# A change to a kernel

A Trainium2 kernel in Tile. Each change is traced through the code before it is run; then its result is given, and at the end why.

## The inputs

From the reference program:

~~~python
D_MODEL = 1024
BATCH = 1
SEQ = 2048
DEPTH = 1
HEAD_DIM = 64
MIX_WIDTH = D_MODEL
ATTN_HEADS = 6
ATTN_KV_HEADS = 2
ATTN_GROUP = ATTN_HEADS // ATTN_KV_HEADS
ATTN_WIDTH = ATTN_HEADS * HEAD_DIM
ATTN_KV_WIDTH = ATTN_KV_HEADS * HEAD_DIM
WINDOW = 128
BLOCK_Q = 128
N_BUCKETS = 32
MAX_EXACT = N_BUCKETS // 2
MAX_DISTANCE = WINDOW
RWKV_HEADS = 6
RWKV_HEAD_DIM = 64
RWKV_WIDTH = RWKV_HEADS * RWKV_HEAD_DIM
D_DECAY_LORA = 32
D_AAA_LORA = 32
D_MV_LORA = 16
D_GATE_LORA = 64
RWKV_SHIFT_COLS = 3 * RWKV_WIDTH + D_DECAY_LORA + D_AAA_LORA + D_GATE_LORA
MEM_TOKENS = 256
MEM_HEADS = 4
MEM_WIDTH = MIX_WIDTH - ATTN_WIDTH - RWKV_WIDTH
IN_BASE = ATTN_WIDTH + 2 * ATTN_KV_WIDTH + RWKV_SHIFT_COLS + MEM_WIDTH
D_FF = 2816
CONV_WIDTH = 3
EPS = 1e-6
GN_EPS = 64e-5
L2_EPS = 1e-12
kernel_name = "hybrid_swa_rwkv7_memory_convffn"
~~~

The reference program's inputs, by name, type and shape:

~~~text
x: float32 [1, 2048, 1024]
mem: float32 [1, 256, 1024]
rel_bias: float32 [32, 6]
mix_norm_g: float32 [1, 1024]
w_in: float32 [1, 1024, 2176]
w_in_vres: float32 [0, 1024, 16]
attn_q_norm: float32 [1, 64]
attn_k_norm: float32 [1, 64]
attn_sinks: float32 [1, 6]
rwkv_mu: float32 [1, 1280]
rwkv_mu_vres: float32 [0, 16]
rwkv_w0: float32 [1, 384]
rwkv_w2: float32 [1, 32, 384]
rwkv_a0: float32 [1, 384]
rwkv_a2: float32 [1, 32, 384]
rwkv_v0: float32 [0, 384]
rwkv_v2: float32 [0, 16, 384]
rwkv_g2: float32 [1, 64, 384]
rwkv_k_k: float32 [1, 384]
rwkv_k_a: float32 [1, 384]
rwkv_r_k: float32 [1, 6, 64]
rwkv_ln_w: float32 [1, 384]
rwkv_ln_b: float32 [1, 384]
mem_norm_g: float32 [1, 1024]
w_mem_kv: float32 [1, 1024, 512]
mem_q_norm: float32 [1, 64]
mem_k_norm: float32 [1, 64]
w_out: float32 [1, 1024, 1024]
ffn_norm_g: float32 [1, 1024]
w_up: float32 [1, 1024, 5632]
conv_w: float32 [1, 3, 5632]
conv_b: float32 [1, 5632]
w_down: float32 [1, 2816, 1024]
~~~

## The kernel

This version passes the check below. Parts that the changes do not touch are left out, as marked.

~~~python
import heapq
import math
import re
from contextlib import ExitStack, contextmanager
import numpy as np
import concourse.bass as bass
from concourse import mybir
F32 = mybir.dt.float32
F32R = mybir.dt.float32r
I32 = mybir.dt.int32
AF = mybir.ActivationFunctionType
ALU = mybir.AluOpType
AX = mybir.AxisListType
PSUM = bass.MemoryType.PSUM
P = 128
SEQ = 2048
D = 1024
KC = D // P
NT = SEQ // P
BLK = 512
NB = SEQ // BLK
TPB = BLK // P
# ... lines 23 to 44 left out
class View:
# ... lines 46 to 49 left out
    def __getitem__(self, idx):
        idx = idx if isinstance(idx, tuple) else (idx,)
        shape, box = [], []
        for d, n in enumerate(self.shape):
            i = idx[d] if d < len(idx) else slice(None)
            if isinstance(i, slice):
# ... lines 56 to 61 left out
    def rearrange(self, pat, **kw):
        lhs, rhs = ([g.strip("()").split() for g in re.findall(r"\([^)]*\)|\S+", s)] for s in pat.split("->"))
        size = dict(kw)
        for g, n in zip(lhs, self.shape):
            free = [x for x in g if x not in size]
            for x in free:
                size[x] = n // math.prod(size[y] for y in g if y != x)
        return self._to(("rearrange", (pat,), kw), [math.prod(size[x] for x in g) for g in rhs])
    def bitcast(self, dt):
        return self._to(("bitcast", (dt,), {}), self.shape, dt=dt)
    def unsqueeze(self, i):
        return self._to(("unsqueeze", (i,), {}), self.shape[:i] + (1,) + self.shape[i:])
    def broadcast_to(self, shape):
        return self._to(("broadcast_to", (shape,), {}), shape)
    def ap(self, off, pattern):
        return self._to(("ap", (off, pattern), {}), [n for _, n in pattern])
# ... lines 78 to 84 left out
        self.pool, self.shape, self.dt, self.name, self.tag, self.bufs = pool, shape, dt, name, tag, bufs
# ... lines 86 to 92 left out
    def __init__(self, name, bufs, space=None, side=None):
        self.name, self.bufs, self.space, self.side = name, bufs, space, side
        self.rings, self.users, self.obj = {}, [], None
    def tile(self, shape, dt, name, tag=None, bufs=None):
        t = Tile_(self, shape, dt, name, tag, bufs or self.bufs)
        return View(t, (), shape, tuple((0, n) for n in shape), dt)
class Op:
    __slots__ = ("eng", "fn", "a", "k", "dur", "lat", "deps", "succ", "n", "ready", "start", "end", "low", "level", "order", "head", "boost")
class Recorder:
# ... lines 102 to 111 left out
    def pool(self, name, bufs, space=None, side=None):
# ... lines 113 to 131 left out
    def add(self, eng, fn, a, k):
# ... lines 133 to 137 left out
        for v, w in [(v, False) for v in ins] + [(v, True) for v in outs]:
            t = v.t
            o.deps.add(t.pool.op)
# ... lines 141 to 144 left out
            for p, b, pw in t.log:
                if (w or pw) and p is not o and all(x0 < y1 and y0 < x1 for (x0, x1), (y0, y1) in zip(b, box)):
                    o.deps.add(p)
# ... lines 148 to 294 left out
class Engine_:
    def __init__(self, rec, name):
        self.rec, self.name = rec, name
    def __getattr__(self, fn):
        return lambda *a, **k: self.rec.add(self.name, fn, a, k)
# ... lines 300 to 315 left out
def cost(eng, fn, a, k):
# ... lines 317 to 338 left out
    if eng == "gpsimd":
        if k.get("op") == ALU.pow:
# ... lines 341 to 347 left out
class K:
# ... lines 349 to 351 left out
    def consts(self):
        nc, tc, a = self.nc, self.tc, self.a
        p = self.rec.pool("const", 1)
        self.cp = p
        c = p.tile([P, CSTW], F32, name="cst")
        nc.sync.dma_start(out=c[:, 0:P], in_=a["cst"][:, 0:P])
        nc.sync.dma_start(out=c[:, P:], in_=a["cst"][:, P:])
        self.c = {n: c[:, o:o + w] for n, (o, w) in CST.items()}
        pp = p.tile([P, PPW], F32, name="pp")
        nc.sync.dma_start(out=pp, in_=a["pp"])
        self.pp = {n: pp[:, o:o + w] for n, (o, w) in PPC.items()}
        self.ident = self.c["ident"]
        self.mh = self.cp.tile([P, 10], F32, name="mh")
        nc.vector.memset(self.mh, -0.5)
        self.one = self.cp.tile([P, 1], F32, name="one")
        nc.vector.memset(self.one, 1.0)
    def bcast(self, tile, vec, n):
        self.nc.sync.dma_start(out=tile, in_=bass.AP(vec.tensor, 0, [[0, P], [1, n]]))
    def setup(self, p, r):
        nc, a = self.nc, self.a
        v = nc.vector
        self.lnw = p.tile([P, 384], F32, name="lnw")
        self.bcast(self.lnw, a["rwkv_ln_w"], 384)
        self.lnb = p.tile([P, 384], F32, name="lnb")
        self.bcast(self.lnb, a["rwkv_ln_b"], 384)
        self.sink = p.tile([P, 6], F32, name="sink")
        self.bcast(self.sink, a["attn_sinks"], 6)
        self.w2 = p.tile([98, 384], F32R, name="w2")
        self.a2 = p.tile([96, 384], F32R, name="a2")
        self.g2 = [p.tile([P, 384], F32R, name=f"g2{n}") for n in "hl"]
        sel = self.c["sel"]
        for dst, src, n in ((self.w2, a["w2p"], 98), (self.a2, a["a2p"], 96)):
            raw, hi, lo = [r.tile([P, 384], F32R if k else F32, name="uv", bufs=4)[0:n] for k in range(3)]
            nc.sync.dma_start(out=raw, in_=src)
            self.split_in(raw, hi, lo)
            nc.vector.tensor_scalar(out=raw, in0=hi.bitcast(F32), scalar1=sel[0:n, 0:1], scalar2=None, op0=ALU.mult)
            nc.vector.scalar_tensor_tensor(out=dst, in0=lo.bitcast(F32), scalar=sel[0:n, 1:2], in1=raw,
                                           op0=ALU.mult, op1=ALU.add)
        raw = r.tile([P, 384], F32, name="uv", bufs=4)
        nc.sync.dma_start(out=raw, in_=a["g2p"])
        self.split_in(raw, *self.g2)
        pp = self.pp
        self.nkk = p.tile([P, 3], F32, name="nkk")
        v.tensor_scalar(out=self.nkk, in0=pp["k_k"], scalar1=-1.0, scalar2=None, op0=ALU.mult)
        self.hka = p.tile([P, 3], F32, name="hka")
        v.tensor_scalar(out=self.hka, in0=pp["k_a"], scalar1=0.5, scalar2=None, op0=ALU.mult)
        self.oka = p.tile([P, 3], F32, name="oka")
        v.tensor_scalar(out=self.oka, in0=pp["k_a"], scalar1=-0.5, scalar2=1.0, op0=ALU.mult, op1=ALU.add)
        self.ha0 = p.tile([P, 3], F32, name="ha0")
        v.tensor_scalar(out=self.ha0, in0=pp["a0"], scalar1=0.5, scalar2=None, op0=ALU.mult)
        self.ga = p.tile([P, 1], F32, name="ga")
        v.scalar_tensor_tensor(out=self.ga, in0=pp["gq"], scalar=0.125, in1=pp["gk"], op0=ALU.mult, op1=ALU.mult)
        self.gm = p.tile([P, 1], F32, name="gm")
        v.scalar_tensor_tensor(out=self.gm, in0=pp["gmq"], scalar=0.125, in1=pp["gmk"], op0=ALU.mult, op1=ALU.mult)
        self.om = p.tile([P, 10], F32, name="om")
        v.tensor_scalar(out=self.om, in0=pp["mu"], scalar1=-1.0, scalar2=1.0, op0=ALU.mult, op1=ALU.add)
        self.carry = [p.tile([P, 10], F32, name=f"carry{n}") for n in range(2)]
        nc.vector.memset(self.carry[0], 0.0)
        self.rsb = p.tile([P, NT, 10], F32, name="rsb")
# ... lines 411 to 417 stand in the diff
        for t in self.S + self.ND + [self.TD] + self.X:
            nc.gpsimd.memset(t, 0.0)
    def bias_table(self, ps, p):
        nc, a, ts = self.nc, self.a, p["t"]
        rb = p["x"].tile([33, 6], F32, name="rb", bufs=1)
        nc.vector.memset(rb[32:33], 1.0)
        nc.sync.dma_start(out=rb[0:32], in_=a["rel_bias"])
        oh = p["r"].tile([33, 384], F32, name="oh", tag="bkt", bufs=4)
        nc.sync.dma_start(out=oh, in_=a["oneh"])
        t = ps.tile([P, 512], F32, name="pb", tag="ip")
        nc.tensor.matmul(t[0:6, 0:384], rb, oh, start=True, stop=True)
        s = p["r"].tile([6, 384], F32, name="bs", tag="bkt", bufs=4)
        nc.vector.tensor_copy(out=s, in_=t[0:6, 0:384])
        d = self.dp.tile([6, 384], F32, name="bias_d")
        nc.sync.dma_start(out=d, in_=s)
        ex = p["r"].tile([P, P], F32, name="ex", tag="bkt", bufs=4)
        nc.sync.dma_start(out=ex, in_=a["exch"])
        yield
        for q in range(3):
            tb = p["r"].tile([P, 2, 256], F32, name="tb", tag="ar", bufs=2)
            nc.sync.dma_start(out=tb, in_=d.ap(2 * q * 384, [[1, P], [384, 2], [1, 256]]))
            t = ps.tile([P, 512], F32, name="pb2", tag="ip")
            nc.tensor.matmul(t, ex, tb.rearrange("p h k -> p (h k)"), start=True, stop=True)
            o = p["r"].tile([P, 512], F32, name="tbo", tag="ar", bufs=2)
            nc.vector.tensor_copy(out=o, in_=t)
            self.later(self.dbias[:, q * 512:(q + 1) * 512], o)
    def split_in(self, raw, hi, lo):
        self.nc.scalar.copy(out=hi, in_=raw)
        self.nc.vector.tensor_tensor(out=lo, in0=raw, in1=hi.bitcast(F32), op=ALU.subtract)
        return hi, lo
    def piece(self, wp, src, q, n=(4, 4), raw=None, pre="w"):
        if raw is None:
            raw = wp.tile([P, 512], F32, name=pre + "raw", bufs=n[0])
        self.nc.sync.dma_start(out=raw, in_=src[:, q * 512:(q + 1) * 512])
        return self.split_in(raw, *(wp.tile([P, 512], F32R, name=pre + k, bufs=n[1]) for k in ("hi", "lo")))
    def weights(self, wp, src, n=(4, 4), pre="w"):
        return [self.piece(wp, src, q, n, None, pre) for q in range(2)]
    def later(self, o, i):
        self.nc.sync.dma_start(out=o, in_=i)
    def rms(self, xt, xp, junk):
        nc = self.nc
        ss = xp.tile([P, 1], F32, name="ss", bufs=4)
        nc.scalar.activation(out=junk, in_=xt, func=AF.Square, accum_out=ss)
        nc.vector.tensor_scalar(out=ss, in0=ss, scalar1=1.0 / D, scalar2=1e-6, op0=ALU.mult, op1=ALU.add)
        rs = xp.tile([P, 1], F32, name="rs", bufs=8)
        nc.gpsimd.tensor_tensor(out=rs, in0=ss, in1=self.mh[:, 0:1], op=ALU.pow)
        return rs
    def x_rms(self, p, src):
        xt = p["x"].tile([P, D], F32, name="xt", bufs=2)
        self.nc.sync.dma_start(out=xt, in_=src)
        return self.rms(xt, p["x"], self.tp.tile([P, D], mybir.dt.bfloat16, name="vt", tag="vt", bufs=1))
    def first(self, p, ps, hh, hl):
        nc = self.nc
        g = p["r"].tile([P, 32, 32], F32, name="g0", tag="nb", bufs=1).rearrange("p a b -> p (a b)")
        self.bcast(g, self.a["mix_norm_g"], D)
        for t in range(TPB):
            xt = (p["x"].tile([P, D], F32, name="xt", bufs=2) if t < 2 else
                  p["r"].tile([P, 12, P], F32, name="x0", tag="gmk", bufs=2)
                  .rearrange("p a b -> p (a b)")[:, 0:D])
            nc.sync.dma_start(out=xt, in_=self.a["x"][t * P:(t + 1) * P])
            rs = self.rms(xt, p["x"], self.tp.tile([P, D], mybir.dt.bfloat16, name="vt", tag="vt", bufs=1))
            nc.vector.scalar_tensor_tensor(out=xt, in0=xt, scalar=rs, in1=g, op0=ALU.mult, op1=ALU.mult)
            for q in range(2):
                tp = ps.tile([P, 512], F32, name="tp", tag="ip")
                for k in range(4):
                    kc = 4 * q + k
                    nc.tensor.transpose(tp[:, k * P:(k + 1) * P], xt[:, kc * P:(kc + 1) * P], self.ident)
                k, c = slice(4 * q, 4 * q + 4), slice(t * P, (t + 1) * P)
                self.split_in(tp.rearrange("p (k t) -> p k t", k=4), hh[:, k, c], hl[:, k, c])
    def x_bcast(self, p, ps, rss):
        n = len(rss) * P
        tp = ps.tile([P, 512], F32, name="tps", tag="ip")
        for t, rs in enumerate(rss):
            self.nc.tensor.transpose(tp[:, t * P:(t + 1) * P], rs.broadcast_to([P, P]), self.ident)
        bc = p["x"].tile([P, BLK], F32, name="xb", bufs=1)[:, :n]
        self.nc.scalar.copy(out=bc, in_=tp[:, :n])
# ... lines 494 to 505 left out
    def proj(self, ps, w, hh, hl, tag):
        out = ps.tile([P, 512], F32, name="mm", tag=tag)
        with self.rec.group():
            for kc in range(KC):
                s = slice((kc % 4) * P, (kc % 4 + 1) * P)
                wh, wl = w[kc // 4]
                self.mm3(out, wh[:, s], wl[:, s], hh[:, kc], hl[:, kc], kc == 0, kc == KC - 1)
        return out
    def stats(self, ps, sq, out):
# ... lines 515 to 518 left out
        self.nc.vector.reduce_sum(out=out, in_=tp.rearrange("p (t h d) -> p t h d", t=n, h=2), axis=AX.X)
# ... lines 520 to 525 left out
    def memory(self, p, ps):
        nc, a, ts, rp = self.nc, self.a, p["t"], p["r"]
        dv, rec = nc.vector, self.rec
        rec.boost = BOOST
        hs = []
        for q in range(4):
# ... lines 532 to 540 left out
            sq = rp.tile([P, 768], F32, name="mq", tag="ar", bufs=2)[:, 0:512] if q else rp.tile([P, 512], F32, name="ma", tag="bk", bufs=1)
            nc.scalar.activation(out=sq, in_=raw.rearrange("p k t -> p (k t)"), func=AF.Square)
            if q:
                dv.tensor_tensor(out=acc, in0=acc, in1=sq, op=ALU.add)
# ... lines 545 to 547 left out
        def product(c):
# ... lines 549 to 551 left out
            for kc in range(KC):
                q, k = kc // 2, kc % 2
                s = slice((kc % 4) * P, (kc % 4 + 1) * P)
                self.mm3(o, w[kc // 4][0][:, s], w[kc // 4][1][:, s], hs[q][0][:, k], hs[q][1][:, k],
                         kc == 0, kc == KC - 1)
            return o
        os_ = [product(0), product(1)]
        st = ps.tile([P, 512], F32, name="mst", tag="ip")
        for t in range(2):
            for k in range(2):
                nc.tensor.matmul(st[:, t:t + 1], acc[:, k * 256 + t * P:k * 256 + (t + 1) * P], self.one, start=k == 0, stop=k == 1)
        r = rp.tile([P, 2], F32, name="mr", tag="mst0", bufs=1)
        dv.tensor_scalar(out=r, in0=st[:, 0:2], scalar1=1.0 / D, scalar2=1e-6, op0=ALU.mult, op1=ALU.add)
        rs = rp.tile([P, 2], F32, name="ms", tag="mst1", bufs=1)
        nc.gpsimd.tensor_tensor(out=rs, in0=r, in1=self.mh[:, 0:2], op=ALU.pow)
        bc = self.x_bcast(p, ps, [rs[:, t:t + 1] for t in range(2)])
        for c in range(4):
            o = os_[c] if c < 2 else product(c)
            if c > 1:
                vs.append(rp.tile([P, 256], F32, name="mr", tag="bkt", bufs=4))
            dv.tensor_tensor(out=km[:, c] if c < 2 else vs[-1], in0=o, in1=bc, op=ALU.mult)
        rec.boost = 0
        yield
        r2s = []
        for c in range(2):
            sq = rp.tile([P, 256], F32, name="msq", tag="ar", bufs=2)
            nc.scalar.activation(out=sq, in_=km[:, c], func=AF.Square)
            s = rp.tile([P, 2, 2], F32, name="mst", tag=f"mst{c}", bufs=1)
            self.stats(ps, sq, s)
            r2s.append(s)
            tp = ps.tile([P, 512], F32, name="tpm", tag="ip")
            for t in range(2):
                nc.tensor.transpose(tp[:, t * P:(t + 1) * P], vs[c][:, t * P:(t + 1) * P], self.ident)
            v = rp.tile([P, 256], F32, name="mv", tag="bkt", bufs=4)
            dv.tensor_copy(out=v, in_=tp[:, :256])
            self.later(self.dvm[:, :, c * P:(c + 1) * P], v.rearrange("p (t c) -> p t c", t=2))
        yield
        for c in range(2):
            bc = self.spread(p, ps, self.rstd2(p, r2s[c], 2, True, "m"), 2)
            k = km[:, c]
            dv.scalar_tensor_tensor(out=k, in0=k, scalar=self.gm, in1=bc[:, :256], op0=ALU.mult, op1=ALU.mult)
            for i, r in enumerate(self.halves(ts, k, 256)):
                self.later(self.dkm[i, c], r.bitcast(F32))
    def load_kv(self, kv):
        nc = self.nc
        self.bias = kv.tile([P, 6, 256], F32, name="bias")
        nc.sync.dma_start(out=self.bias.rearrange("p h k -> p (h k)"), in_=self.dbias)
        km = kv.tile([P, 2, 2, 2, 256], F32R, name="km")
        for r in range(2):
            nc.sync.dma_start(out=km[64 * r:64 * r + 64].bitcast(F32).rearrange("p a b c k -> p (a b c) k"),
                                in_=self.dkm.rearrange("a b (c d) k -> d (a b c) k", d=64))
        self.km = km
        self.vm = kv.tile([P, 2, 256], F32, name="vm")
        nc.sync.dma_start(out=self.vm, in_=self.dvm)
    def rstd2(self, p, sums, n, mean, sfx=""):
        nc = self.nc
        s = p["t"].tile([P, TPB, 2], F32, name="s2" + sfx, bufs=2)
        if mean:
            nc.vector.tensor_scalar(out=s[:, :n], in0=sums, scalar1=1.0 / 64, scalar2=1e-6, op0=ALU.mult, op1=ALU.add)
        else:
            nc.vector.tensor_scalar(out=s[:, :n], in0=sums, scalar1=1e-24, scalar2=None, op0=ALU.max)
        r = p["t"].tile([P, TPB, 2], F32, name="r2" + sfx, bufs=2)
# ... lines 614 to 633 stand in the diff
        nc.vector.tensor_copy(out=w[:, :n].rearrange("p t (h d) -> p t h d", h=2),
                              in_=r2[:, :n].unsqueeze(3).broadcast_to([P, n, 2, 64]))
        bc = ps.tile([P, 512], F32, name="bc", tag="ip")
        for t in range(n):
            nc.tensor.transpose(bc[:, t * P:(t + 1) * P], w[:, t], self.ident)
        return bc
    def ip(self, p, ps, side, x_done):
        nc, a, tc = self.nc, self.a, self.tc
        seq = [(b, c) for b in range(NB) for c in ORDER]
        posts = {}
        hh = p["h"].tile([P, KC, BLK], F32R, name="hh")
        hl = p["h"].tile([P, KC, BLK], F32R, name="hl")
        def x_trans(b):
            for kc in range(KC):
                xk = self.x_scale(p, a["xT"][kc * P:(kc + 1) * P, b * BLK:(b + 1) * BLK], bcs[b], self.pp["gx"][:, kc:kc + 1])
                self.split_in(xk, hh[:, kc], hl[:, kc])
        bcs, rss = {}, []
        def ahead(g, q):
            if g + 1 < len(seq):
                w.setdefault(g + 1, []).append(self.piece(p["w"], a["w_ip"][seq[g + 1][1]], q, WB))
        mem, bt = self.memory(p, ps), self.bias_table(ps, p)
        next(mem)
        self.first(p, ps, hh, hl)
        self.setup(p["p1"], p["r"])
        w = {0: self.weights(p["w"], a["w_ip"][seq[0][1]], WB)}
        n = len(ORDER)
        self.ones_row(p)
        for g, (b, c) in enumerate(seq):
            k = g % n
            if g < 9:
                next(mem if g < 2 else bt, None)
            ahead(g, 0)
            if 8 <= k < 12 and b + 1 < NB:
                t = (b + 1) * TPB + k - 8
                rss = rss * (k > 8) + [self.x_rms(p, a["x"][t * P:(t + 1) * P])]
            if k == 13 and b + 1 < NB:
                bcs[b + 1] = self.x_bcast(p, ps, rss)
            o = self.proj(ps, w.pop(g), hh, hl, "mm" if g % 2 or b == NB - 1 else "po")
            ahead(g, 1)
            for q in (g - 2, g - 1):
                if q in posts:
                    next(posts[q], None)
            posts[g] = self.post(b, c, o, p, ps)
            next(posts[g], None)
            if k == n - 1 and b + 1 < NB:
                x_trans(b + 1)
                if b + 2 == NB:
                    x_done()
            side(g)
        for q in (len(seq) - 2, len(seq) - 1, len(seq) - 1):
            next(posts[q], None)
    def halves(self, pool, x, n=BLK):
        return self.split_in(x, *(pool.tile([P, BLK], F32R, name=s, bufs=1)[:, :n] for s in ("qhi", "qlo")))
    def post(self, b, c, o, p, ps):
        nc, a, dv, ts = self.nc, self.a, self.nc.vector, p["t"]
        t0 = b * TPB
        def store(dst, i, src):
            self.later(dst[t0:t0 + TPB, :, i, :].rearrange("t p c -> p t c"),
                       src.rearrange("p (t c) -> p t c", t=TPB))
# ... lines 693 to 696 left out
        if CH_R <= c <= CH_L:
# ... lines 698 to 704 left out
            nc.scalar.copy(out=new, in_=o[:, BLK - 1:BLK])
            s = ts.tile([P, BLK], F32, name=name, bufs=2)
            dv.scalar_tensor_tensor(out=s[:, 1:], in0=o[:, 0:BLK - 1], scalar=mu, in1=r1[:, 1:], op0=ALU.mult, op1=ALU.add)
            dv.scalar_tensor_tensor(out=s[:, 0:1], in0=old, scalar=mu, in1=r1[:, 0:1], op0=ALU.mult, op1=ALU.add)
        if c == CH_L:
            nc.scalar.activation(out=s[0:32], in_=s[0:32], func=AF.Tanh)
            nc.scalar.activation(out=s[64:128], in_=s[64:128], func=AF.Tanh, scale=0.5)
            dv.tensor_scalar(out=s[64:128], in0=s[64:128], scalar1=0.5, scalar2=0.5, op0=ALU.mult, op1=ALU.add)
            hi, lo = self.halves(ts, s)
            c = slice(b * BLK, (b + 1) * BLK)
# ... lines 715 to 719 left out
            nc.scalar.copy(out=self.lo[0:32], in_=hi[32:64].bitcast(F32))
            dv.tensor_copy(out=self.lo[32:64], in_=lo[32:64].bitcast(F32))
            nc.scalar.copy(out=self.lo[64:96], in_=hi[32:64].bitcast(F32))
            return
        if CH_K <= c < CH_V:
# ... lines 725 to 736 left out
            s2 = self.rstd2(p, stat(sq), TPB, False)
            yield
            bc = self.spread(p, ps, s2, TPB)
            dv.scalar_tensor_tensor(out=s, in0=s, scalar=self.nkk[:, j:j + 1], in1=bc, op0=ALU.mult, op1=ALU.mult)
            store(self.drk, 3 + j, s)
            dv.scalar_tensor_tensor(out=th, in0=th, scalar=1.0, in1=s, op0=ALU.add, op1=ALU.mult)
# ... lines 743 to 750 left out
        elif c == CH_KA:
# ... lines 752 to 756 left out
            s2 = self.rstd2(p, stat(sq), TPB, True)
            yield
            bc = self.spread(p, ps, s2, TPB)
# ... lines 760 to 764 left out
        elif CH_V <= c < CH_L or c == CH_VA:
            if c == CH_VA:
                j = 3
                s = ts.tile([P, BLK], F32, name="sh", bufs=2)
                nc.scalar.copy(out=s, in_=o)
# ... lines 770 to 774 left out
            if j < 3:
                heads = lambda x: x.rearrange("p (t h d) -> p t h d", t=TPB, h=2)
                mean = ts.tile([P, TPB, 2], F32, name="vm", bufs=2)
                dv.reduce_sum(out=mean, in_=heads(tp), axis=AX.X)
                dv.tensor_scalar(out=mean, in0=mean, scalar1=1.0 / 64, scalar2=None, op0=ALU.mult)
                dv.tensor_tensor(out=heads(vt), in0=heads(tp), in1=mean.unsqueeze(3).broadcast_to([P, TPB, 2, 64]),
                                 op=ALU.subtract)
                bv = ts.tile([P, BLK], F32, name="sh", bufs=2)
                dv.tensor_tensor(out=bv.rearrange("p (t h d) -> p t h d", t=TPB, h=2),
                                 in0=tp.rearrange("p (t h d) -> p t h d", t=TPB, h=2),
                                 in1=self.bon[:, t0:t0 + TPB, 2 * j:2 * j + 2].unsqueeze(3).broadcast_to([P, TPB, 2, 64]),
                                 op=ALU.mult)
                bt = bv.rearrange("p (t c) -> p t c", t=TPB)
                dv.tensor_tensor(out=bt, in0=bt, op=ALU.add,
                                 in1=self.lnb[:, j * P:(j + 1) * P].unsqueeze(1).broadcast_to([P, TPB, P]))
                self.later(self.dbv[b * BLK:(b + 1) * BLK, j * P:(j + 1) * P].rearrange("(t p) c -> p t c", p=P), bt)
            else:
                nc.scalar.copy(out=vt, in_=tp)
            self.later(self.dv[b * BLK:(b + 1) * BLK, j * P:(j + 1) * P].rearrange("(t p) c -> p t c", p=P),
                       vt.rearrange("p (t c) -> p t c", t=TPB))
        else:
# ... lines 796 to 804 left out
            dv.tensor_scalar(out=sb[:, :, 2 * i:2 * i + 2], in0=stat(sq), scalar1=1.0 / 64, scalar2=1e-6,
                             op0=ALU.mult, op1=ALU.add)
            if i == 4:
                nc.gpsimd.tensor_tensor(out=sb, in0=sb,
                                        in1=self.mh[:, 0:10].unsqueeze(1).broadcast_to([P, TPB, 10]), op=ALU.pow)
    def load_a(self, i, p):
        nc, at = self.nc, p["a"]
# ... lines 812 to 829 left out
        nc, rp = self.nc, p["r"]
# ... lines 831 to 834 left out
        nc, rp = self.nc, p["r"]
# ... lines 836 to 842 left out
        nc, rp = self.nc, p["r"]
# ... lines 844 to 848 left out
    def attention(self, p, ps):
        nc, dv, at = self.nc, self.nc.vector, p["a"]
        small = lambda name, n: at.tile([P, n], F32, name=name, bufs=2)
        va = None
        for i in range(NT):
# ... lines 854 to 858 left out
            def logits(out, c, hh, ks, lo):
                for w in range(2):
                    nc.tensor.matmul(out[:, lo:], q[:, hh, c], ks(w), start=w == 0, stop=w == 1,
                                     skip_group_check=True)
            def window(hh):
                lg = at.tile([P, 3, 256], F32, name="lg", bufs=3)
                for js in ((0, 1), (2,)):
                    pl = ps.tile([P, 512], F32, name="pl", tag="ip")
                    for j in js:
                        o = pl[:, (j % 2) * 256:(j % 2 + 1) * 256]
                        logits(o, j, hh, lambda w: kt[:, lo // P:, 2 * w + hh], lo)
                        dv.scalar_tensor_tensor(out=lg[:, j, lo:], in0=o[:, lo:],
                                                scalar=self.rsb[:, i, 2 * j + hh:2 * j + hh + 1],
                                                in1=self.bias[:, j + 3 * hh, lo:], op0=ALU.mult, op1=ALU.add)
                m, nm, es, den = (small(n, 3) for n in ("m", "nm", "es", "den"))
                dv.reduce_max(out=m, in_=lg[:, :, lo:], axis=AX.X)
                sk = self.sink[:, 3 * hh:3 * hh + 3]
# ... lines 876 to 882 left out
                dv.tensor_tensor(out=den, in0=den, in1=es, op=ALU.add)
# ... lines 884 to 888 left out
            def values(hh, lg, po):
                for w in ws:
# ... lines 891 to 894 left out
                    nc.scalar.copy(out=pt[:, :384], in_=tp[:, :384])
                    nc.tensor.matmul(po[64 * hh:64 * hh + 64, :384], vts[w][:, 64 * hh:64 * hh + 64], pt[:, :384],
                                     start=w == ws[0], stop=w == 1, skip_group_check=True)
            def memory(j):
# ... lines 899 to 903 left out
                dv.reduce_max(out=mm, in_=pl.rearrange("p (h k) -> p h k", h=2), axis=AX.X)
# ... lines 905 to 913 left out
            def mem_values(j, e, pm):
# ... lines 915 to 920 left out
                nc.scalar.copy(out=pt, in_=tp)
# ... lines 922 to 927 left out
            def finish(o, n, first):
                cat = at.tile([P, 3, P], F32, name="cat", bufs=1)
                nc.scalar.copy(out=cat[:, :n], in_=o[:, :n * P].rearrange("p (j t) -> p j t", j=n))
# ... lines 931 to 948 left out
    def rwkv_front(self, i, p, ps, st):
        nc, dv = self.nc, self.nc.vector
        rp = p["r"]
# ... lines 952 to 957 left out
        dv.tensor_scalar(out=sg, in0=sg, scalar1=0.5, scalar2=0.5, op0=ALU.mult, op1=ALU.add)
        pc = ps.tile([P, 512], F32, name="pc", tag="f")
        for j in range(3):
            nc.tensor.matmul(pc[:, j * 130:(j + 1) * 130], sg[:, j * P:(j + 1) * P], self.c["tri"], start=True, stop=True)
        ep = rp.tile([P, 3, 2, 65], F32, name="ep", bufs=1)
        em = rp.tile([P, 3, 2, 65], F32, name="em_", bufs=1)
        pcv = pc[:, :390].rearrange("p (j c t) -> p j c t", j=3, c=2)
        nc.scalar.activation(out=ep, in_=pcv, func=AF.Exp)
        nc.scalar.activation(out=em, in_=pcv, func=AF.Exp, scale=-1.0)
        gam = rp.tile([P, 2, 3], F32, name="gam", bufs=5)
        f["gam"] = gam
        el = rp.tile([P, 3], F32, name="el", bufs=3)
        dv.tensor_copy(out=el, in_=ep[:, :, 1, 64])
        dv.tensor_tensor(out=gam[:, 0], in0=ep[:, :, 0, 64], in1=em[:, :, 1, 0], op=ALU.mult)
        if "gam" in st:
            dv.tensor_tensor(out=st["gam"][:, 1], in0=st["el"], in1=em[:, :, 0, 0], op=ALU.mult)
        st["gam"], st["el"] = gam, el
        f["e"] = ep, em
        return f
    def rwkv_front_g(self, i, f, p, ps, st):
        nc, dv = self.nc, self.nc.vector
        rp = p["r"]
        ep, em = f.pop("e")
        rr = st["rr", i]
        f["ar"] = ar = rp.tile([P, 3, 2, 2, 64], F32, name="ar", bufs=2)
        bk = rp.tile([P, 3, 2, 2, 64], F32, name="bk", bufs=1)
        rv = rr.rearrange("p (q j) (c t) -> p q j c t", q=4, c=2)
        for c in range(2):
            dv.tensor_tensor(out=ar[:, :, c, 0], in0=rv[:, 1, :, c], in1=ep[:, :, c, 0:64], op=ALU.mult)
            dv.tensor_tensor(out=ar[:, :, c, 1], in0=rv[:, 0, :, c], in1=ep[:, :, c, 1:65], op=ALU.mult)
            dv.scalar_tensor_tensor(out=bk[:, :, c, 0], in0=rv[:, 3, :, c], scalar=-0.5, in1=em[:, :, c, 1:65],
                                    op0=ALU.mult, op1=ALU.mult)
            dv.tensor_tensor(out=bk[:, :, c, 1], in0=rv[:, 2, :, c], in1=em[:, :, c, 1:65], op=ALU.mult)
        f["gm"] = gm = rp.tile([P, 12, P], F32, name="gmk", bufs=2)
        mk = self.c["mask"].unsqueeze(1).broadcast_to([P, 3, P])
        for c in range(2):
            gv = gm[:, 6 * c:6 * c + 6].rearrange("p (j h) t -> p h j t", h=2)
            pgs = [ps.tile([P, 512], F32, name="pg", tag="f") for _ in range(2)]
            for j in range(3):
                for hh in range(2):
                    nc.tensor.matmul(pgs[hh][:, j * P:(j + 1) * P],
                                     bk[64 * hh:64 * hh + 64, j, c].rearrange("p a t -> p (a t)"),
                                     ar[64 * hh:64 * hh + 64, j, c].rearrange("p a t -> p (a t)"), start=True, stop=True)
            for hh in range(2):
                dv.tensor_tensor(out=gv[:, hh], in0=pgs[hh][:, :384].rearrange("p (a b) -> p a b", a=3), in1=mk,
                                 op=ALU.mult)
        f["bkt"] = []
        for c in range(2):
            bkt = rp.tile([P, 384], F32, name="bkt", bufs=4)
            f["bkt"].append(bkt)
            tp = ps.tile([P, 512], F32, name="tpb", tag="f")
            for j in range(3):
                nc.tensor.transpose(tp[:, j * P:(j + 1) * P], bk[:, j, c].rearrange("p a t -> p (a t)"), self.ident)
            nc.scalar.copy(out=bkt, in_=tp[:, :384])
        nbd = self.dp.tile([24, 1024], F32, name=f"nbd{i}")
        for q in range(2):
            nc.sync.dma_start(out=nbd[12 * q:12 * q + 12].rearrange("y (s t) -> s y t", s=32),
                              in_=gm[32 * q:32 * q + 32, :, 32 * q:32 * q + 32])
        nb = rp.tile([96, 32, 32], F32, name="nb", bufs=1)
        nc.sync.dma_start(out=nb.rearrange("y s t -> y (s t)"),
# ... lines 1018 to 1024 stand in the diff
        for s in range(31):
            nj, w = s // 4 + 1, 31 - s
            dv.tensor_tensor(out=tmp[:, :nj, :w], in0=x[:, :nj, s:s + 1].broadcast_to([96, nj, w]),
                            in1=nb[:, s:s + 1, s + 1:].broadcast_to([96, nj, w]), op=ALU.mult)
            dv.tensor_tensor(out=x[:, :nj, s + 1:], in0=x[:, :nj, s + 1:], in1=tmp[:, :nj, :w], op=ALU.add)
        xbd = self.dp.tile([96, 256], F32, name=f"xbd{i}")
        nc.sync.dma_start(out=xbd, in_=x.rearrange("p j t -> p (j t)"))
        f["xbd"] = xbd
    def rwkv_front_b(self, i, f, p, ps, st):
        nc, dv = self.nc, self.nc.vector
        rp, xbd = p["r"], f["xbd"]
        xa = rp.tile([P, 6, 32], F32, name="xa", bufs=2)
        for g in range(4):
            nc.sync.dma_start(out=xa[g:P:4], in_=xbd.ap(6144 * g, [[32, 32], [1024, 6], [1, 32]]))
# ... lines 1039 to 1045 stand in the diff
        p1 = ps.tile([P, 512], F32, name="p1", tag="ch")
        for k in range(3):
            for r in (slice(0, 64), slice(64, 128)):
                nc.tensor.matmul(p1[r, k * 32:(k + 1) * 32], nd[r, k, r], xT[r, k], start=True, stop=True)
        for g in range(4):
            r = slice(32 * g, 32 * g + 32)
            nc.scalar.copy(out=td[r, :, r], in_=p1[r, 0:96].rearrange("p (k t) -> p k t", k=3))
        px = ps.tile([P, 512], F32, name="px", tag="ch")
        for k in range(3):
            for r in (slice(0, 64), slice(64, 128)):
                nc.tensor.matmul(px[r, k * 32:(k + 1) * 32], td[r, k, r], xa[r, 3 + k], start=True, stop=True)
        for g in range(4):
            r = slice(32 * g, 32 * g + 32)
            nc.scalar.copy(out=xt[0:32, g:12:4, 32:64], in_=px[r, 0:96].rearrange("p (k t) -> p k t", k=3))
    def rwkv_chain(self, i, f, p, ps, st):
        nc, dv = self.nc, self.nc.vector
        rp = p["r"]
        f["uv"] = st["uv", i]
        y = rp.tile([P, 384], F32, name="y", bufs=1)
        for c in range(2):
            n = 2 * i + c
            S, Sn = self.S[n % 2], self.S[(n + 1) % 2]
            uv, gm, ar, bkt = f["uv"][c], f["gm"][:, 6 * c:6 * c + 6], f["ar"], f["bkt"][c]
            xt, qa = f["xt"][:, 6 * c:6 * c + 6], rp.tile([64, 384], F32, name="qa", bufs=1)
            pq = ps.tile([P, 512], F32, name="pq", tag="ch")
            for h in range(6):
# ... lines 1072 to 1079 stand in the diff
            for h in range(6):
                r = 64 * (h % 2)
                nc.tensor.matmul(pu[r:r + 64, h * 64:(h + 1) * 64], xt[:, h], qa[:, h * 64:(h + 1) * 64],
                                 start=True, stop=True)
            for hh in range(2):
                v = lambda t, r: t[r:r + 64, :384].rearrange("p (j h d) -> p h j d", j=3, h=2)[:, hh]
                nc.scalar.copy(out=v(uv, 0), in_=v(pu, 64 * hh))
            if n < 2 * NT - 1:
                pS = ps.tile([P, 512], F32, name="pS", tag="ch")
                for h in range(6):
                    r = 64 * (h % 2)
# ... lines 1091 to 1101 stand in the diff
                                 uv[r, h * 64:(h + 1) * 64], start=False, stop=True, skip_group_check=True)
            nc.scalar.copy(out=y[64 * c:64 * c + 64], in_=pq[64:128, :384])
        f["y"] = y
    def rwkv_norm(self, i, f, p, ps, st):
        nc, dv = self.nc, self.nc.vector
        rp = p["r"]
        (lgd, bv), y = st["lr", i], f["y"]
        v6 = lambda t: t.rearrange("p (h d) -> p h d", h=6)
        sq = rp.tile([P, 384], F32, name="ysq", bufs=1)
        nc.scalar.activation(out=sq, in_=y, func=AF.Square)
# ... lines 1112 to 1118 stand in the diff
                                    op0=ALU.mult, op1=ALU.mult)
        dv.tensor_tensor(out=y, in0=y, in1=bv, op=ALU.add)
        pg = ps.tile([P, 512], F32, name="pgt", tag="ch")
        for k in range(2):
            nc.tensor.matmul(pg[:, :384], lgd, self.g2[k], start=k == 0, stop=k == 1)
        dv.tensor_tensor(out=y, in0=y, in1=pg[:, :384], op=ALU.mult)
        tp = ps.tile([P, 512], F32, name="tpy", tag="ch")
        for j in range(3):
            nc.tensor.transpose(tp[:, j * P:(j + 1) * P], y[:, j * P:(j + 1) * P], self.ident)
        cat = rp.tile([P, 384], F32, name="catb", tag="ysq", bufs=1)
        nc.scalar.copy(out=cat, in_=tp[:, :384])
        self.later(self.dcat[i][:, 3:6], cat.rearrange("p (j t) -> p j t", j=3))
    def outproj(self, p, ps):
        nc, a, dv, op = self.nc, self.a, self.nc.vector, p["o"]
        ch = op.tile([P, KC, BLK], F32R, name="ch", bufs=1)
        cl = op.tile([P, KC, BLK], F32R, name="cl", bufs=1)
        for b in range(NB):
            col = slice(b * BLK, (b + 1) * BLK)
            for kc in range(KC):
                raw = op.tile([P, TPB, P], F32, name="cr", bufs=3)
                nc.sync.dma_start(out=raw, in_=self.dcat[b * TPB:(b + 1) * TPB, :, kc, :].rearrange("t p c -> p t c"))
                self.split_in(raw.rearrange("p t c -> p (t c)"), ch[:, kc], cl[:, kc])
            ss = op.tile([P, BLK], F32, name="ss", bufs=1)
            for m in range(KC):
                xk = op.tile([P, BLK], F32, name="xk", bufs=3)
                nc.sync.dma_start(out=xk, in_=a["xT"][m * P:(m + 1) * P, col])
                o = self.proj(ps, self.weights(op, a["w_op"][m], (3, 4)), ch, cl, "mm" if m % 2 or b < OPB else "po")
                dv.tensor_tensor(out=xk, in0=o, in1=xk, op=ALU.add)
                nc.sync.dma_start(out=self.dx2[m, :, col], in_=xk)
                sq = op.tile([P, BLK], F32, name="sq", bufs=2) if m else ss
                nc.scalar.activation(out=sq, in_=xk, func=AF.Square)
                if m:
                    dv.tensor_tensor(out=ss, in0=ss, in1=sq, op=ALU.add)
            st = ps.tile([P, 512], F32, name="st2", tag="mm")
            for t in range(TPB):
                nc.tensor.matmul(st[:, t:t + 1], ss[:, t * P:(t + 1) * P], self.one, start=True, stop=True)
            s = op.tile([P, TPB], F32, name="s", bufs=2)
            dv.tensor_scalar(out=s, in0=st[:, 0:TPB], scalar1=1.0 / D, scalar2=1e-6, op0=ALU.mult, op1=ALU.add)
            r = op.tile([P, TPB], F32, name="r", bufs=2)
            nc.gpsimd.tensor_tensor(out=r, in0=s, in1=self.mh[:, 0:TPB], op=ALU.pow)
            tp = ps.tile([P, 512], F32, name="tpr", tag="mm")
            nc.tensor.transpose(tp[0:TPB, 0:P], r, self.ident)
            rt = op.tile([TPB, P], F32, name="rt", bufs=2)
            nc.scalar.copy(out=rt, in_=tp[0:TPB, 0:P])
            nc.sync.dma_start(out=self.drs[b], in_=rt)
    def combined(self, lo, hi, tile):
        dv = self.nc.vector
        b11, b12, b21, b22 = lo[:, :BLK], lo[:, BLK:], hi[:, :BLK], hi[:, BLK:]
        t1, t2, t4 = (tile() for _ in range(3))
        dv.tensor_tensor(out=t1, in0=b12, in1=b11, op=ALU.subtract)
        dv.tensor_tensor(out=t2, in0=b22, in1=t1, op=ALU.subtract)
        dv.tensor_tensor(out=b12, in0=b22, in1=b12, op=ALU.subtract)
        dv.tensor_tensor(out=t4, in0=b21, in1=t2, op=ALU.subtract)
        return b11, b21, t2, t1, b12, b22, t4
    def to_dram(self, dst, lo, hi, tile):
        for m, t in enumerate(self.combined(lo, hi, tile)):
            self.nc.sync.dma_start(out=dst[m], in_=t)
    def from_dram(self, slots, nk, src, tile):
        for m, (h, l) in enumerate(slots):
# ... lines 1178 to 1194 left out
    def operands(self, w1, w2, src):
# ... lines 1196 to 1212 left out
        s1 = sub(a21, a22, ALU.add)
        s2 = sub(s1, a11)
        yield put(s2, w1, WA)
        yield put(s1, w1, WA)
        yield put(sub(a11, a21), w2, WBB)
        yield put(sub(a12, s2), w2, WBB)
        yield put(a22, w2, WBB)
    def seven(self, ps, w, slots, nk, use):
        x, y, z = (ps.tile([P, BLK], F32, name="u" + t, tag=t) for t in ("f", "ch", "ip"))
        for i, o in enumerate((x, z, x, y, x, y, x)):
            (wh, wl), (h, l) = next(w), slots[i]
            with self.rec.group():
                for k in range(nk):
                    s = slice(k * P, (k + 1) * P)
# ... lines 1227 to 1230 left out
    def ffn_up(self, j, slots, w1, w2, up, ps):
        nc, a, dv = self.nc, self.a, self.nc.vector
# ... lines 1233 to 1235 left out
        us = [up.tile([P, HALF + 2], F32, name="ub", bufs=UB) for _ in cs]
        for u, c in zip(us, cs):
            dv.tensor_copy(out=u[:, 0:2], in_=self.ucar[:, c])
        lo, hi = slice(2, 2 + BLK), slice(2 + BLK, 2 + HALF)
        k = {}
        def use(i, o):
            if i in (0, 2, 3):
                k[i] = up.tile([P, BLK], F32, name="kt", bufs=TB)
                nc.scalar.copy(out=k[i], in_=o)
            if i == 1:
                dv.tensor_tensor(out=us[0][:, lo], in0=o, in1=k[0], op=ALU.add)
            elif i == 4:
                dv.tensor_tensor(out=us[1][:, hi], in0=o, in1=k[3], op=ALU.add)
            elif i == 5:
                dv.tensor_tensor(out=us[0][:, hi], in0=o, in1=k[2], op=ALU.add)
            elif i == 6:
                nc.scalar.copy(out=us[1][:, lo], in_=o)
        self.seven(ps, self.operands(w1, w2, lambda i, q: a["w_up"][cs[i]][:, q * 512:(q + 1) * 512]), slots, 4, use)
        r = []
        for u, c in zip(us, cs):
# ... lines 1256 to 1258 left out
            for d in (1, 0):
                dv.scalar_tensor_tensor(out=uc, in0=u[:, d:HALF + d], scalar=cw[:, c, d:d + 1], in1=uc, op0=ALU.mult,
                                        op1=ALU.add)
# ... lines 1262 to 1264 left out
        dv.tensor_tensor(out=g, in0=g, in1=v, op=ALU.mult)
        return g
    def ffn_down(self, i, k0, nk, slots, w1, w2, ps, acc):
        lo, hi = slice(0, BLK), slice(BLK, HALF)
        m1, m2 = acc[:, i], acc[:, i + 4]
        to = [(m1[:, lo],), (m1[:, lo],), (m1[:, hi],), (m2[:, hi],), (m2[:, hi],), (m1[:, hi],), (m2[:, lo],)]
        def use(s, o):
            for c in to[s]:
                self.nc.vector.tensor_tensor(out=c, in0=o, in1=c, op=ALU.add)
        self.seven(ps, self.operands(w1, w2, lambda c, q: self.a["w_down"][i + 4 * c][:, (k0 + nk * q) * P:(k0 + nk * (q + 1)) * P]),
                   slots, nk, use)
    def feed_forward(self, ps):
# ... lines 1277 to 1300 left out
        for half in range(2):
            col = slice(half * HALF, (half + 1) * HALF)
# ... lines 1303 to 1314 left out
    def run(self):
# ... lines 1316 to 1321 left out
        self.dv = dp.tile([SEQ, 512], F32, name="dv_")
# ... lines 1323 to 1330 left out
        self.dg = [[dp.tile([7, P, BLK], F32, name=f"dg{h}_{k}") for k in range(NFC // 2)] for h in range(2)]
# ... lines 1332 to 1340 left out
            def tile(s_, shape, dt, name, tag):
                return pss[tag].tile(shape, dt, name=name, tag=tag)
# ... lines 1343 to 1376 left out
        def side(g):
            for _ in range(starts.get(g, 0)):
                next(rw, None)
            if atn and (g - 52) * 72 // 16 >= 0:
                for _ in range((g - 51) * 72 // 16 - (g - 52) * 72 // 16):
# ... lines 1382 to 1396 left out
        for _ in rw:
# ... lines 1398 to 1404 left out
        hp, rp = pool("h2", 1), pool("fr0", 1)
# ... lines 1406 to 1416 left out
def consts_np():
# ... lines 1418 to 1424 left out
    for ch in range(2):
        for j in range(65):
            t = j - 1
            for s in range(64):
                tri[64 * ch + s, 65 * ch + j] = -C0 * (float(s <= t) - float(s <= 31))
# ... lines 1430 to 1451 left out
def layout(i):
# ... lines 1453 to 1456 left out
    r["xT"], r["memT"] = r["x"].T, g["mem"].reshape(256, D).T
# ... lines 1458 to 1477 left out
    put("mu", g["rwkv_mu"][0].reshape(10, P).T)
    put("k_k", g["rwkv_k_k"][0].reshape(3, P).T)
    put("k_a", g["rwkv_k_a"][0].reshape(3, P).T)
    put("r_k", g["rwkv_r_k"][0].reshape(3, P).T)
    put("a0", g["rwkv_a0"][0].reshape(3, P).T)
    for n, k in (("gq", "attn_q_norm"), ("gk", "attn_k_norm"), ("gmq", "mem_q_norm"), ("gmk", "mem_k_norm")):
        put(n, np.tile(g[k][0], 2)[:, None])
    put("gx", np.concatenate([g["mix_norm_g"][0].reshape(KC, P).T, g["mem_norm_g"][0].reshape(KC, P).T], axis=1))
    put("gf", g["ffn_norm_g"][0].reshape(KC, P).T)
    put("cw", g["conv_w"][0].reshape(3, 2 * NFC, P).transpose(2, 1, 0))
    put("cb", g["conv_b"][0].reshape(2 * NFC, P).T)
# ... lines 1489 to 1496 left out
def kernel(**inputs):
# ... lines 1498 to 1508 left out
    return np.ascontiguousarray(np.asarray(r.results[0]["out0"]).T).reshape(1, SEQ, D)
~~~

## The check

Each version is built for the chip and then run in the instruction-level simulator with its race detector on. The run must end, and the outputs must be finite and agree with the reference within bounds. A version can fail by a data race, a semaphore race, a deadlock, NaN or inf, wrong values, a read of memory that it has not written, or a refusal by the build. The simulator fills memory that was never written with NaN and refuses most reads of bytes that still belong to an earlier tile. Tile gives a tile its slot at its first write; tiles of one tag take their slots in the order in which the code first writes them, while other ready work may be reordered; a deadlock over slots is found when the kernel is built.

## Change 1, to the kernel above

~~~diff
--- before.py
+++ after.py
@@ -411,7 +411,7 @@
         self.bon = p.tile([P, NT, 6], F32, name="bon")
     def setup_b(self, p):
         nc = self.nc
-        self.S = [p.tile([P, 3, P], F32, name=f"S{i}") for i in range(2)]
+        self.S = [p.tile([P, 3, 64], F32, name=f"S{i}") for i in range(2)]
         self.ND = [p.tile([P, 3, P], F32, name=f"ND{i}") for i in range(1)]
         self.TD = p.tile([P, 3, P], F32, name="TD")
         self.X = [p.tile([64, 12, 64], F32, name=f"X{i}") for i in range(2)]
@@ -614,20 +614,6 @@
         nc.gpsimd.tensor_tensor(out=r[:, :n], in0=s[:, :n], in1=self.mh[:, 0:2 * n].rearrange("p (a b) -> p a b", b=2),
                                 op=ALU.pow)
         return r
-    def rsqrt(self, pool, x, n):
-        dv = self.nc.vector
-        i = pool.tile([P, n], I32, name="rq_i", bufs=2)
-        y = pool.tile([P, n], F32, name="rq_y", bufs=2)
-        t = pool.tile([P, n], F32, name="rq_t", bufs=2)
-        h = pool.tile([P, n], F32, name="rq_h", bufs=2)
-        dv.tensor_scalar(out=i, in0=x.bitcast(I32), scalar1=1, scalar2=None, op0=ALU.logical_shift_right)
-        dv.tensor_scalar(out=y.bitcast(I32), in0=i, scalar1=-1.0, scalar2=float(0x5F3759DF), op0=ALU.mult, op1=ALU.add)
-        dv.tensor_scalar(out=h, in0=x, scalar1=-0.5, scalar2=None, op0=ALU.mult)
-        for _ in range(3):
-            dv.tensor_tensor(out=t, in0=h, in1=y, op=ALU.mult)
-            dv.tensor_tensor(out=t, in0=t, in1=y, op=ALU.mult)
-            dv.scalar_tensor_tensor(out=y, in0=t, scalar=1.5, in1=y, op0=ALU.add, op1=ALU.mult)
-        return y
     def spread(self, p, ps, r2, n):
         nc = self.nc
         w = p["t"].tile([P, TPB, P], F32, name="wide", tag="vt", bufs=1)
@@ -1018,7 +1004,7 @@
                           in_=nbd.ap(0, [[0, 4], [1024, 24], [1, 1024]]))
         nd = self.ND[0]
         for g in range(4):
-            dv.tensor_copy(out=nd[32 * g:32 * g + 32, :, 32 * g:32 * g + 32], in_=gm[0:32, g:12:4, 32:64])
+            nc.gpsimd.tensor_copy(out=nd[32 * g:32 * g + 32, :, 32 * g:32 * g + 32], in_=gm[0:32, g:12:4, 32:64])
         x = rp.tile([96, 8, 32], F32, name="xinv", bufs=2)
         nc.scalar.copy(out=x, in_=self.c["x0"][0:96].rearrange("p (j t) -> p j t", j=8))
         tmp = rp.tile([96, 8, 32], F32, name="xtmp", bufs=1)
@@ -1039,7 +1025,7 @@
         f["xt"] = xt = self.X[i % 2]
         for q in range(2):
             for g in range(4):
-                nc.scalar.copy(out=xt[32 * q:32 * q + 32, g:12:4, 32 * q:32 * q + 32], in_=xa[32 * g:32 * g + 32, 3 * q:3 * q + 3])
+                nc.gpsimd.tensor_copy(out=xt[32 * q:32 * q + 32, g:12:4, 32 * q:32 * q + 32], in_=xa[32 * g:32 * g + 32, 3 * q:3 * q + 3])
         xT = rp.tile([P, 3, 32], F32, name="xT", bufs=2)
         dv.transpose(out=xT.rearrange("p a b -> p (a b)"), in_=xa[:, 0:3].rearrange("p a b -> p (a b)"))
         nd, td = self.ND[0], self.TD
@@ -1072,8 +1058,9 @@
                 m = P if h == 0 else 64
                 nc.tensor.matmul(pq[0:m, h * 64:(h + 1) * 64], gm[64:128, h, 0:m], uv[64:128, h * 64:(h + 1) * 64],
                                  start=h == 0, stop=False, skip_group_check=True)
-            for j in range(3):
-                nc.tensor.matmul(pq[:, j * P:(j + 1) * P], ar[:, j, c].rearrange("p a t -> p (a t)"), S[:, j],
+            for h in range(6):
+                r = slice(64 * (h % 2), 64 * (h % 2) + 64)
+                nc.tensor.matmul(pq[:, h * 64:(h + 1) * 64], ar[r, h // 2, c].rearrange("p a t -> p (a t)"), S[r, h // 2],
                                  start=False, stop=True, skip_group_check=True)
             nc.scalar.copy(out=qa, in_=pq[0:64, :384])
             pu = ps.tile([P, 512], F32, name="pu", tag="ch")
@@ -1091,11 +1078,8 @@
                     nc.tensor.matmul(pS[r:r + 64, h // 2 * 64:(h // 2 + 1) * 64], bkt[:, h * 64:(h + 1) * 64],
                                      uv[:, h * 64:(h + 1) * 64], start=True, stop=True)
                 sv = pS[:, :192].rearrange("p (j k) -> p j k", j=3)
-                for hh in range(2):
-                    r, k = slice(64 * hh, 64 * hh + 64), slice(64 * hh, 64 * hh + 64)
-                    dv.tensor_tensor(out=Sn[r, :, k], in0=sv[r], in1=S[r, :, k], op=ALU.add)
-                    dv.tensor_tensor(out=Sn[r, :, k], in0=Sn[r, :, k],
-                                     in1=f["gam"][r, c].unsqueeze(2).broadcast_to([64, 3, 64]), op=ALU.mult)
+                dv.tensor_tensor(out=Sn, in0=sv, in1=S, op=ALU.add)
+                dv.tensor_tensor(out=Sn, in0=Sn, in1=f["gam"][:, c].unsqueeze(2).broadcast_to([P, 3, 64]), op=ALU.mult)
             for h in range(6):
                 r = slice(0, P if h else 64)
                 nc.tensor.matmul(pq[64:128, h * 64:(h + 1) * 64], gm[r, h, 64:128],
@@ -1112,7 +1096,8 @@
         s2 = rp.tile([P, 6], F32, name="s2", bufs=3)
         dv.reduce_sum(out=s2, in_=v6(sq), axis=AX.X)
         dv.tensor_scalar(out=s2, in0=s2, scalar1=1.0 / 64, scalar2=64e-5, op0=ALU.mult, op1=ALU.add)
-        s3 = self.rsqrt(rp, s2, 6)
+        s3 = rp.tile([P, 6], F32, name="s3", bufs=2)
+        nc.gpsimd.tensor_tensor(out=s3, in0=s2, in1=self.mh[:, 0:6], op=ALU.pow)
         for h in range(6):
             d = slice(64 * h, 64 * h + 64)
             dv.scalar_tensor_tensor(out=y[:, d], in0=y[:, d], scalar=s3[:, h:h + 1], in1=self.lnw[:, d],
~~~

### Trace

1. Hunks in order.
- H1: `self.S` shrinks from `[P, 3, P]` to `[P, 3, 64]` F32.
- H2: `rsqrt` is removed, with tags `rq_i`, `rq_y`, `rq_t`, `rq_h`.
- H3: the four copies `gm` → `nd` move from VectorE to GpSimd.
- H4: the eight copies `xa` → `xt` move from ScalarE to GpSimd.
- H5: three 128-row matmuls into `pq` (PSUM, tag "ch") become six 64-row matmuls, operands `ar[r, h // 2, c]` and `S[r, h // 2]`.
- H6: the state update `Sn` becomes two full-partition VectorE ops; reads `pS`, `S`, `gam`.
- H7: `s3` is a new tile (bufs=2), written by a GpSimd `pow` from `s2` and `self.mh`.

2. H1. Each `S` falls from 1536 to 768 bytes a partition, so space shrinks. First writer: `for t in self.S + self.ND + [self.TD] + self.X: nc.gpsimd.memset(t, 0.0)` covers the whole new tile. At n=0 the read of `S[0]` sees zeros that were written.

3. H2. The only printed caller of `rsqrt` is the line H7 replaces. The dependencies that go away lie among its own four tiles, plus the read of `s2` and the reads of its result, and H7 re-creates those two on `s3`.

4. H3. g=0: `nd[0:32, :, 0:32]` ← `gm[0:32, 0:12:4, 32:64]`, shape [32,3,32] on both sides. g=3: `nd[96:128, :, 96:128]` ← `gm[0:32, 3:12:4, 32:64]`, indices 3, 7, 11, inside 12. Both operands are SBUF, so GpSimd's lack of a PSUM port does not matter. Is `gm` written first? `dv.tensor_tensor(out=gv[:, hh], ...)` covers all 12 slices over c, hh, and Tile orders the cross-engine read. For g=1..3 the input starts at partition 0 and the output at 32, 64, 96. The Trainium skill does not say whether the builder accepts that shift on a GpSimd copy; it stays open as a possible refusal.

5. H3 neighbours on GpSimd: the four copies write disjoint partition blocks of `nd` and read only `gm`, which VectorE wrote. None reads what the previous Pool instruction wrote. The off-diagonal blocks keep the memset zeros.

6. H4. q=0, g=0: `xt[0:32, 0:12:4, 0:32]` ← `xa[0:32, 0:3]`. q=1, g=3: `xt[32:64, 3:12:4, 32:64]` ← `xa[96:128, 3:6]`. `X` is [64,12,64], so both are in range. `xa` is filled by four DMAs `xa[g:P:4]`, tracked as writers. The later ScalarE write `xt[0:32, g:12:4, 32:64]` touches other bytes than these copies. The partition shift question of step 4 recurs here.

7. H6 values. `pS[r:r + 64, h // 2 * 64:(h // 2 + 1) * 64]` for h=0..5 fills partitions 0–63 (even h) and 64–127 (odd h), columns 0–191. `sv = pS[:, :192]` is therefore wholly written, shape [128,3,64], equal to `S`. One input is in PSUM, one in SBUF. `f["gam"][:, c]` is [P,3], broadcast to [P,3,64]; both SBUF inputs start at partition 0. The old loop read the same `gam` bytes in two halves, so the point of first read is unchanged. The arithmetic equals the old diagonal blocks.

8. H5 values. `ar[r, j, c]` flattened is [64,128], the stationary operand; `S[r, j]` is [64,64]; the output is [128,64]. The old block-diagonal `S[:, j]` gave columns j·128+64·hh+d from rows 64·hh..64·hh+63 only. With h = 2j+hh that column is h·64+d, which is what the new matmul writes. The sums agree.

9. H5 written-bits. The first loop's h=0 has `start=True` with m=128: it clears the bank's bits on all four quadrants and sets columns 0–63. h=1..5 write partitions 0–63, columns 64–383. The new matmuls have `start=False`: they add on partitions 0–63 and on columns 0–63, and overwrite partitions 64–127 of columns 64–383, where bits are clear. That is the same element-wise outcome as before.

10. H5 placement. `pq = ps.tile([P, 512], F32, ...)` is 2048 bytes a partition, one bank. Row tile by operand start partition:
- first loop, last trip h=5: `gm[64:128, ...]`, row 64, output partitions 0–63;
- new h=0: r=0:64, row 0, columns 0–63, all 128 partitions;
- h=1: row 64, columns 64–127;
- h=2: row 0, columns 128–191;
- h=5: row 64, columns 320–383.
Consecutive matmuls thus alternate between row tiles 0 and 64 and write the same bank on the same four quadrants.

11. Can these writes overlap in time? The Trainium skill, "TensorE: Matmul & The Clock Gate", states that matmuls on different row groups run concurrently, starting about 4 ns apart; program order of start and end does not keep them apart. The Trainium skill, "PSUM — Partial Sum Buffer", states that different row tiles cannot access one bank at the same time, that software must synchronise them, and that two such writes into one bank × quadrant raised the collision error at four or more fp32 columns. Each matmul here has 64 columns.

12. Does a line separate them? Tile gives two TensorE instructions on one tile queue order only. Between h=0 and h=1 no other engine's access stands: the next read, `nc.scalar.copy(out=qa, in_=pq[0:64, :384])`, follows the loop. The old matmuls used all 128 rows, so this pairing did not exist. Elsewhere the kernel separates row tiles: `pgs[hh]` gives each its own PSUM tile, and `p1[r, ...]`, `px[r, ...]` send row 0 to quadrants 0–1 and row 64 to quadrants 2–3. The new loop has neither. The conflict arises at i=0, c=0, and on each of the 32 chunks after it. The recorder's ordering lines are partly left out; the printed ones add no semaphore between these matmuls.

13. H7. `self.mh` is [P,10], memset to -0.5, so `mh[:, 0:6]` is written and matches `s2` [P,6]. `s2` ≥ 64e-5, so the power is finite. All three operands are SBUF from partition 0. `s3` is written whole before `scalar=s3[:, h:h + 1]` reads it; its readers need no later `s3` slot, so two buffers form no cycle. The instruction reads only VectorE-written bytes.

14. Weighing. Shapes, values, first writes and space close in steps 2, 7, 8, 9 and 13. A refusal of the partition-shifted GpSimd copies would come first, at build, but it is only possible and no printed line shows it. The bank conflict of steps 10–12 follows from the operands' start partitions on every schedule, first at `pq` in chunk n=0. The forecast is a PSUM bank conflict between TensorE writes from row tiles 0 and 64, reported as a data race.

Verdict before the run: it fails with a data race (chance of passing: 17 in 100).

### Result

The version failed with a data race.

~~~text
PsumBankConflict: PSUM bank conflict (core 0): PE WRITE(pq_2731) and the earlier PE WRITE(pq_2731) both use PSUM bank 3, partitions 0-31, and nothing orders them: the earlier instruction is PE instruction #1043 and engine PE is only synchronized with PE instructions through #1005. PSUM collision: two Tensor Engine matmuls from different row tiles (stationary operands at SBUF partitions 64 and 0, tiling mode 64x128) write the same PSUM bank quadrant (partitions 0-127 and 0-127) without ordering. The PE array runs different row tiles of one tiling mode concurrently; on trn2 this is NRT error 1004 (PSUM_COLLISION) at 4 or more fp32 columns per matmul and silently wrong sums at 1-2 columns.
Prior Instruction I-2732 :  PE Matmult wait:S[DMAHW0_49]>=272 out=[dt.float32@pq_2731_set:[[512, 128], [1, 64]]] in=[dt.float32@uv_1538_set+24576:[[384, 64], [1, 64]], dt.float32@gmk_1376_set+98304:[[1536, 64], [1, 128]]] start_tensor_calc=True stop_tensor_calc=False tile_size=(64, 128) tile_position=(64, 0) 
Current Instruction I-2741 :  PE Matmult out=[dt.float32@pq_2731_set:[[512, 128], [1, 64]]] in=[dt.float32@S0_112_set:[[192, 64], [1, 64]], dt.float32@ar_1335_set:[[768, 64], [1, 128]]] start_tensor_calc=False stop_tensor_calc=True tile_size=(64, 128) tile_position=(0, 0) 
~~~

## Trying a fix

Steps 10 to 12 found this fault. I-2732 is the first loop's h=0 at row tile 64; I-2741 is the new loop's h=0 at row tile 0. Both write `pq_2731` in bank 3. The repair tried here is to complete row 64's writes before row 0's start.

~~~diff
--- before.py
+++ after.py
@@ -1058,10 +1058,11 @@
                 m = P if h == 0 else 64
                 nc.tensor.matmul(pq[0:m, h * 64:(h + 1) * 64], gm[64:128, h, 0:m], uv[64:128, h * 64:(h + 1) * 64],
-                                 start=h == 0, stop=False, skip_group_check=True)
-            for h in range(6):
-                r = slice(64 * (h % 2), 64 * (h % 2) + 64)
-                nc.tensor.matmul(pq[:, h * 64:(h + 1) * 64], ar[r, h // 2, c].rearrange("p a t -> p (a t)"), S[r, h // 2],
-                                 start=False, stop=True, skip_group_check=True)
-            nc.scalar.copy(out=qa, in_=pq[0:64, :384])
+                                 start=h == 0, stop=True, skip_group_check=True)
+            for hh in (1, 0):
+                r = slice(64 * hh, 64 * hh + 64)
+                for h in range(hh, 6, 2):
+                    nc.tensor.matmul(pq[:, h * 64:(h + 1) * 64], ar[r, h // 2, c].rearrange("p a t -> p (a t)"), S[r, h // 2],
+                                     start=False, stop=True, skip_group_check=True)
+                nc.scalar.copy(out=qa, in_=pq[0:64, :384])
             pu = ps.tile([P, 512], F32, name="pu", tag="ch")
             for h in range(6):
~~~

All nine row-64 matmuls now precede a ScalarE read of `pq[0:64, :384]`. The three row-0 matmuls overwrite columns it reads, so they wait for it; a second copy then completes `qa`. No tile or byte is added. The first loop now has `stop=True`, which leaves the written-bits alone. The remaining risk is a hidden race among the moved GpSimd copies. Chance of passing: 77 in 100.

The patched version passed the check.

The run confirms that the ScalarE copy between the two halves of the loop orders them; the patched version was not run on a chip. This cures the fault and keeps the compact `S`, the two-operation update and the GpSimd copies. It adds one ScalarE copy per chunk, which serves only as the wait, since the second copy rewrites all of `qa`. "overwrite columns it reads" is false: with `start=False` the row-0 matmuls add there, which is still a write that has to wait for the read.

## Why change 1 failed

The rule is the one that step 11 takes from "PSUM — Partial Sum Buffer": different row tiles must not write one bank at once, and software must order them. With 64 columns a chip raises error 1004 when such writes overlap; that was not run. The `gm` loop stands in the passing kernel too. What protected it is that the matmuls right after it use all 128 rows, so no second row tile of that mode follows it unordered.

The trace in hindsight. Steps 10–12 decided it: row tiles 0 and 64 writing one bank of `pq` unordered. The pair met first differs from the one argued: step 12 examined new h=0 against h=1, and step 10 listed only the `gm` loop's h=5; the message names that loop's h=0 against new h=0. Step 10's "the same four quadrants" is false for that h=5, which by its own line writes partitions 0–63 only; it holds among the new loop's matmuls. Step 12 is false in "each of the 32 chunks after it": 2 × 16 = 32 chunks in all, so 31 follow. Step 12 also rested partly on left-out recorder lines; the message shows no ordering there. The refusal doubt of steps 4 and 6 is settled: the build accepted the partition-shifted GpSimd copies, and the patched version keeps them.

To carry over. When a 128-row matmul is split into matmuls of fewer rows, list the operand start partition, tile size and output quadrants of every matmul writing that PSUM bank, the earlier ones of the accumulation included. Two row tiles of one tiling mode on one bank × quadrant need separate PSUM tiles or quadrants, or a wait or an explicit drain for the earlier matmuls to complete, such as a wait through another engine's access, since queue order does not separate them.
